# A change to a kernel

A Trainium2 kernel in raw Bass. Each change is traced through the code before it is run; then its result is given, and at the end why.

## The inputs

From the reference program:

~~~python
D_MODEL = 1024
BATCH = 1
SEQ = 512
DEPTH = 1
N_META = 16
BLOCK = 128
META_PAD = BLOCK - N_META
HEAD_DIM = 64
SB_HEADS = (D_MODEL // 2) // HEAD_DIM
RWKV_HEADS = (D_MODEL // 2) // HEAD_DIM
SB_WIDTH = SB_HEADS * HEAD_DIM
RWKV_WIDTH = RWKV_HEADS * HEAD_DIM
MIX_WIDTH = SB_WIDTH + RWKV_WIDTH
D_FF = 2816
W_LORA = 32
A_LORA = 32
G_LORA = 96
N_RWKV_COLS = 3 * RWKV_WIDTH + W_LORA + A_LORA + G_LORA
IN_COLS = 3 * SB_WIDTH + N_RWKV_COLS
RMS_EPS = 1e-6
LNX_EPS = 64e-5
GRID_W = 64
A_HEADS = 4
B_HEADS = 8
NA_ROWS_MAX = 8
NA_COLS = 16
C_HEADS = 8
C_KV_HEADS = 2
WINDOW = 128
T5_BUCKETS = 32
T5_MAX_DIST = 128
N_BRANCH = 3
BRANCH_W = 512
A_COLS = 3 * A_HEADS * 2 * HEAD_DIM
B_COLS = 3 * B_HEADS * HEAD_DIM
C_COLS = (C_HEADS + 2 * C_KV_HEADS) * HEAD_DIM
IN_COLS_2 = A_COLS + B_COLS + C_COLS
EPS = 1e-6
NEG = -1e30
_drawn_inputs = setup_inputs
def setup_inputs(seed=0):
    out = dict(first_inputs(seed))
    for name, value in second_inputs(seed + 1).items():
        if name != "x":
            out[name + "_2"] = value
    return out
def setup_inputs(seed=0):
    import zlib
    import numpy as np
    out = dict(_drawn_inputs(seed))
    spreads = {}
    factors = {'ffn1_norm': 4.651,
     'mix_norm': 2.909,
     'rwkv_w_up': 3.522,
     'rwkv_k_k': 20.167,
     'rwkv_k_a': 2.77,
     'rwkv_lnx_w': 21.291,
     'rwkv_lnx_b': 21.362,
     'ffn2_norm': 6.824,
     'lambda_q2_2': 4.614,
     'lambda_k2_2': 175.288,
     'subln_gain_2': 2.885,
     'sink_logits_2': 66.333,
     'norm_ffn2_2': 3.049}
    for name, (base, spread) in spreads.items():
        noise = np.random.default_rng([zlib.crc32(name.encode()), seed]).standard_normal(out[name].shape)
        drawn = base * np.exp(spread * noise) if base else spread * noise
        out[name] = __import__('jax').numpy.asarray(drawn.astype(out[name].dtype))
    for name, factor in factors.items():
        out[name] = (out[name] * factor).astype(out[name].dtype)
    return out
~~~

## The kernel

This version passes the check below. Parts that the changes do not touch are left out, as marked.

~~~python
import itertools
import math
from contextlib import ExitStack
import numpy as np
import concourse.bass as bass
from concourse import mybir
F32 = mybir.dt.float32
F32R = mybir.dt.float32r
ALU = mybir.AluOpType
ACT = mybir.ActivationFunctionType
AX = mybir.AxisListType
D = 1024
DT = D // 128
NM, SEQ = 16, 512
L = NM + SEQ
HALF = L // 2
DFF = 2816
FT = DFF // 128
HD = 64
# ... lines 20 to 23 left out
CH = 64
# ... lines 25 to 28 left out
NR, NSPLIT = 4, 3
SLOT = 1024
NREL = L + SEQ - 1
FRONT = CH - NM
LP = FRONT + L
VECS = {}
def _vec_columns():
    at = 0
# ... lines 37 to 42 left out
        at += n
    return at
# ... lines 45 to 51 stand in the diff
    + [f"level_{b}" for b in LEVELS])}
C_RESET = C_CHUNK + 64 * len(CHUNK)
NCONST = C_RESET + L
def shape_constants():
    c = np.zeros((128, NCONST), np.float32)
    p, f = np.arange(128)[:, None], np.arange(128)[None, :]
    def put(name, m):
        c[:, CONSTS[name]:CONSTS[name] + 128] = m
# ... lines 60 to 65 stand in the diff
    put("sb_mask", np.where(f == 127, -NEG, np.where(f < p, 0.0, NEG)))
    def put_chunk(name, m):
        c[:, CHUNK[name]:CHUNK[name] + CH] = m
    s, t = p % CH, np.arange(CH)[None, :]
# ... lines 70 to 122 left out
SEMAPHORES = (
    ["load", "cst", "eps", "small", "gate_up", "rows", "stored"]
    + [f"x{k}" for k in range(DT)] + [f"w_in{i}" for i in range(NR)]
    + ["w_hi", "w_lo", "w_used",
# ... lines 127 to 130 left out
       "kn", "lora", "sig", "asig", "ksq", "lw", "ran", "dec", "dinv", "knorm", "am", "kp", "rk", "rkb", "kroot",
       "ends", "chi", "rho", "bonus", "guard", "rec", "kk", "kappa", "kap", "beta",
       "cleared", "scored", "nb", "xc", "fscored", "turned", "bcv", "t1", "tu", "xv", "vh",
# ... lines 134 to 145 stand in the diff
           "g_scaled": ("nb", 9), "g_prod": ("xc", 9), "g_sum": ("t1", 9), "m_lo": ("rs", 9),
           "qk2": ("qk", 8), "v_out2": ("v_out", 5)}
class Waits:
    def __init__(self, engine, sems):
        self.engine, self.sems, self.passed = engine, sems, {}
    def wait_ge(self, name, value):
        if value > self.passed.get(name, 0):
            self.passed[name] = value
            self.engine.wait_ge(self.sems[name], value + GOES_ON.get(name, ("", 0))[1])
def taken_in_turn(takes, slots):
    at = {}
    for i, (name, _) in enumerate(takes):
        at[name] = (i % slots, takes[i - slots][1] if i >= slots else ("load", 0))
    return at
ROOTS = [2, 4, 5, 6, 8, 10, 11, 12]
# ... lines 161 to 165 left out
def mixer_units():
    units = [("a", h, i) for h in range(4) for i in range(4)]
    for p in range(4):
        units += [("b", p, g) for g in range(4)]
        if p == 0:
            units.append(("root", 0, 0))
# ... lines 172 to 182 stand in the diff
    def event(name, *keys):
        made[name] = made.get(name, 0) + 1
        for key in keys:
            count[name, key] = made[name]
    for u, step in mixer_order(units, "PE"):
        kind, h, i = u
        heads = kind in ("a", "b", "c")
        if step == "scores" and kind == "a":
            event("a_z", (u, 0))
        if step == "scores" and heads:
            event("a_z", (u, 1))
        if step == "turn" and kind != "root":
# ... lines 195 to 202 stand in the diff
        if step == "pt" and heads:
            event("a_pt")
            event("a_pt", u)
        if step == "pt" and kind == "fin":
            event("yh", h)
        if step == "exp" and heads:
            event("a_exp", (u, 0))
            event("a_exp", (u, 1))
            if kind == "c":
                event("a_sexp", u)
        if step == "square" and kind == "a":
            event("a_sq", u)
        if step == "yh" and kind in ("b", "c") and i == 3:
# ... lines 216 to 222 stand in the diff
                event("a_min", (u, 0))
                event("a_min", (u, 1))
            event("a_sum", (u, 0))
            event("a_sum", (u, 1))
# ... lines 227 to 230 left out
        if step == "join" and kind in ("a", "b", "c"):
            if kind == "c":
                event("a_den", u)
# ... lines 234 to 240 stand in the diff
            event("yl", (4 if kind == "b" else 8) + h)
    return count
def build(nc, dram, out):
    ctx = ExitStack()
    with ctx:
        S = {name: ctx.enter_context(nc.semaphore("s_" + name)) for name in SEMAPHORES}
# ... lines 247 to 250 left out
        def place(name, at, *shape, dtype=F32):
            n = -(-int(np.prod(shape)) // 8) * 8
            assert at % 8 == 0 and at + n <= total_cols, (name, at, n, total_cols)
            while name in names:
                name += "_"
            names.add(name)
            t = nc.alloc_sbuf_tensor_at(name, [128, *shape], dtype, offset=base + 4 * at)
            return t[tuple(slice(None) for _ in range(len(shape) + 1))], at + n
        X, at = place("X", 0, DT, L)
        WR, at = place("WR", at, NR, SLOT)
        WH, at = place("WH", at, NSPLIT, SLOT, dtype=F32R)
        WL, at = place("WL", at, NSPLIT, SLOT, dtype=F32R)
        CST, at = place("CST", at, NCONST)
        VEC, at = place("VEC", at, NVEC)
        RT, at = place("RT", at, L)
        TMP, at = place("TMP", at, 4, L)
        SM, at = place("SM", at, 64)
        ENDS, at = place("ENDS", at, 4, 1 + SEQ // CH)
        EPSV = SM[:, 62:64]
        RCOL = SM[:, 56:61]
        AT_N = at
        NHI, at = place("NHI", at, DT, L, dtype=F32R)
        NLO, at = place("NLO", at, DT, L, dtype=F32R)
        FREE = at
        ACC, _ = place("ACC", (total_cols - L) // 8 * 8, L)
        HH, at = place("HH", FREE, FT, L, dtype=F32R)
        HL, at = place("HL", at, FT, L, dtype=F32R)
        PS = ctx.enter_context(nc.psum_tensor("PS", [128, 8, 512], F32))
        bias_rows = nc.dram_tensor("bias_rows", [2, 12, NREL], F32).ap()
        Y, KEEP = place("Y", FREE, DT, L)
        QK, at = place("QK", KEEP, 8, L)
        V, at = place("V", at, 5, 512)
        AT_RKV = at
        GAP = AT_RKV - KEEP
        CHANNELS, at = place("CHANNELS", KEEP, GAP + 12 * LP)
        RKV = CHANNELS[:, GAP:].rearrange("p (a n) -> p a n", a=12)
        WA, at = place("WA", at, L)
        XG, AFTER_XG = place("XG", at, L)
        RAW, _ = place("RAW", AFTER_XG, 2, L + 1)
        LORA, _ = place("LORA", AFTER_XG + 4 * L, 2, 512)
        KEEPS, at = place("KEEPS", AT_N, 4, 1344)
        PROD, at = place("PROD", at, 1344)
        RENEW, at = place("RENEW", at, 1344)
        assert at <= FREE
        AFTER, _ = place("AFTER", AFTER_XG, 1792)
        TURNED = [TMP.rearrange("p a n -> p (a n)")[:, 0:1792], AFTER]
        KAPPA, BETA = (CHANNELS[:, 4 * LP * i:4 * LP * (i + 1)].rearrange("p (a n) -> p a n", a=4) for i in range(2))
        LORA_G, at = place("LORA_G", KEEP + 8 * LP, 512)
        ST, at = place("ST", at, 2, 4, HD)
        assert at <= AT_RKV
        BOTH = CHANNELS[:, 0:2 * GAP].rearrange("p (w n) -> p w n", w=2)
        KROOT, _ = place("KROOT", AFTER_XG + 4 * L + 1024, HALF)
        BONUS, AFTER_BONUS = place("BONUS", AFTER_XG, 4, L)
        DEC, at = place("DEC", AT_N, 4, L)
        T, at = place("T", at, 12, L)
# ... lines 306 to 308 left out
        KAPPA_T, BETA_T = KAPPA[:, :, FRONT:LP], BETA[:, :, FRONT:LP]
        chunk_homes = []
        flat_tmp = TMP.rearrange("p a n -> p (a n)")
        def chunk_home(s, at, small):
# ... lines 313 to 316 left out
            if small is None:
                rest = []
# ... lines 319 to 321 left out
            else:
                rest = [flat_tmp[:, small + 256 * i:small + 256 * i + 256].rearrange("p (a n) -> p a n", a=4)
# ... lines 324 to 326 left out
        at = chunk_home(0, AT_N, None)
        at = chunk_home(1, at, None)
        at = chunk_home(2, at, 0)
        assert at <= FREE
        at = chunk_home(3, AFTER_BONUS, 768)
# ... lines 332 to 340 stand in the diff
        VA, at = place("VA", at, 5, 512)
        VB, at = place("VB", at, 5, 512)
        VC, AFTER_V = place("VC", at, 5, 128)
        ROWS, at = place("ROWS", AFTER_V, 2, NREL)
        HOT, at = place("HOT", at, NREL)
        TAB, at = place("TAB", at, 12)
        WIN, at = place("WIN", at, NREL)
        YL, at = place("YL", AFTER_V, 12, SEQ, dtype=F32R)
        VT, _ = place("VT", AFTER_V + 8 * SEQ - 64, 4, L)
        OA, _ = place("OA", AFTER_V + 8 * SEQ, 16, 128)
        VMB, at = place("VMB", at, 6, 128)
        STAT, at = place("STAT", at, 6, 5, 2)
        NSINK, at = place("NSINK", at, NH)
        NORMS, at = place("NORMS", at, 4, 16)
        SQUARED, at = place("SQUARED", at, 128)
# ... lines 356 to 362 stand in the diff
        assert at <= AFTER_V
        P, at = place("P", AT_N, 6, L)
        PT, at = place("PT", at, 2, 896)
        HANK, at = place("HANK", at, 2, 912)
        BIAS, at = place("BIAS", at, 3, 544)
        assert at <= FREE
        SINK = SM[:, 8:16]
        def cst(name, rows=128, cols=128):
            return CST[0:rows, CONSTS[name]:CONSTS[name] + cols]
        def vec(name, i=0, lo=0, hi=128):
            return VEC[lo:hi, VECS[name] + i:VECS[name] + i + 1]
        def pcols(pair, R, lo=0, hi=128):
# ... lines 375 to 388 left out
        U = unit_places(dram)
        scale = HD ** -0.5
        def ffn_takes(f):
            s = FFN[f][5]
            takes = []
# ... lines 394 to 399 left out
        def heads_takes(root, sem):
            first = [(("head", sem, 0), (sem, 1)), (("root", root), ("rt", ROOTS[root]))]
            return first + [(("head", sem, i), (sem, i + 1)) for i in range(1, 8)]
        def qk2_made(i):
            return ("qk2", i + 1 + min(max(i - 7, 0), 12))
        def value_takes(name, copies, sem):
            return [((name, x), (sem, copies)) for x in range(3)]
        prep_order = [("lora", 0, 0), ("lora", 0, 1), ("ss",), ("lora", 1, 0), ("lora", 1, 1), ("ksp", 0), ("lora", 2, 0),
                      ("lora", 2, 1), ("ksp", 1), ("lora", 3, 0), ("lora", 3, 1), ("ksp", 2), ("ksp", 3), ("bs", 0),
# ... lines 409 to 414 stand in the diff
        takes = []
# ... lines 416 to 425 stand in the diff
        takes += [(("head", "qk2", i), qk2_made(i)) for i in range(8, 21)]
        takes += [(("b_t", x), ("v_out2", 13)) for x in range(4)]
        takes += [(("head", "qk2", i), qk2_made(i)) for i in range(21, 26)] + value_takes("c_v", 18, "v_out2")
        takes += [(("lam",), ("lam", 3))]
        pair_of.update(taken_in_turn(takes, 4))
        takes = []
# ... lines 432 to 437 left out
            return [(("h", f, m), ("h_lo", FT * f + m + 1)) for m in range(FT)]
        def square_tmp(s):
# ... lines 440 to 446 stand in the diff
        takes += square_tmp(6) + ffn_tmp(3) + square_tmp(7)
        tmp_of = taken_in_turn(takes, 4)
# ... lines 449 to 452 left out
        units = mixer_units()
        count = mixer_counts(units)
        heads_of = [u for u in units if u[0] in ("a", "b", "c")]
        place_of = {u: k for k, u in enumerate(heads_of)}
        fin_after = {u: sum(v in place_of for v in units[:units.index(u)]) for u in units if u[0] == "fin"}
        after_fin = {u: v for v, u in zip(units, units[1:]) if v[0] == "fin"}
        def ahead(u, n):
            k = place_of[u] - n
            return heads_of[k] if k >= 0 else None
# ... lines 462 to 465 left out
        def pe_product(e, q, pair_name, parts, halves, R, done, ready=None):
# ... lines 467 to 469 left out
            for name, n in parts:
                i = U[name]
                q.wait_ge("w_lo", i + 1)
                wh, wl = WH[:, i % NSPLIT, :], WL[:, i % NSPLIT, :]
                for k in range(n):
                    if ready:
                        q.wait_ge(*ready(kt))
                    hi, lo = halves(kt)
# ... lines 478 to 522 left out
        def act_split(e, q, i):
            if i < len(plan):
                w = plan[i][1].shape[1]
                q.wait_ge(f"w_in{i % NR}", 16 * (i // NR + 1))
                q.wait_ge("w_used", i - NSPLIT + 1)
                e.activation(WH[:, i % NSPLIT, 0:w], WR[:, i % NR, 0:w], ACT.Copy).then_inc(S["w_hi"], 1)
        def dve_split(e, q, i):
            if i < len(plan):
                w = plan[i][1].shape[1]
                q.wait_ge("w_hi", i + 1)
                e.tensor_tensor(WL[:, i % NSPLIT, 0:w], WR[:, i % NR, 0:w],
                                WH[:, i % NSPLIT, 0:w].bitcast(F32), ALU.subtract).then_inc(S["w_lo"], 1)
# ... lines 535 to 734 left out
        for kind, p in ("z", 0), ("z", 1), ("t", 0), ("z", 2), ("v", 0), ("t", 1), ("z", 3), ("v", 1), ("t", 2), ("v", 2), ("t", 3), ("v", 3):
# ... lines 736 to 893 left out
                e.tensor_tensor_scan(RAN, CST[:, C_RESET:C_RESET + L], SIG, 0.0, ALU.mult, ALU.add).then_inc(S["ran"], 1)
# ... lines 895 to 1090 left out
        def four(bank, w=64):
# ... lines 1092 to 1119 left out
        def dve_rwkv(e, q):
            for c, k in mixed_order:
# ... lines 1122 to 1129 left out
                if k == 1:
# ... lines 1131 to 1137 left out
                    ident = CST[:, CHUNK["ident"]:CHUNK["ident"] + CH].unsqueeze(1).broadcast_to([128, 8, CH])
# ... lines 1139 to 1150 left out
                if k == 13:
                    q.wait_ge("ks", c + 1)
                    q.wait_ge("vh", c + 1)
                    e.tensor_tensor(RS, four(chunk_bank["ks", c][0]), VH, ALU.add).then_inc(S["rs"], 1)
                if k == 15:
                    q.wait_ge("updated", c + 1)
                    e.tensor_tensor(STT, four(chunk_bank["update", c][0]), ST[:, c % 2], ALU.add).then_inc(S["grown"], 1)
                    q.wait_ge("grown", c + 1)
                    q.wait_ge("outs", c - 1)
                    e.tensor_tensor(ST[:, 1 - c % 2], STT, ENDS[:, :, c:c + 1].broadcast_to([128, 4, HD]),
                                    ALU.mult).then_inc(S["state"], 1)
        def pool_rwkv(e, q):
            q.wait_ge("rho", 4)
            for c, k in mixed_order:
                NB, XC, TU, BCV, LT, PM, VH = chunk_homes[c % 4]
                if 3 <= k < 13 and k % 2 == 1:
                    x = (k - 3) // 2
                    q.wait_ge("nb", c + 1)
# ... lines 1169 to 1258 stand in the diff
        def row_bank(i):
            return 2 * pair_of["brow", i // 2][0] + i % 2
        grid_tiles = ([slice(0, NM)] + [slice(NM + 128 * t, NM + 128 * t + 128) for t in range(4)]
# ... lines 1262 to 1375 left out
        def probs(u, x):
            kind, h, i = u
            if kind == "a":
                return P[:, p_slot(u) + x, :]
            total = NM + 128 * blocks_of(u)
            return P[:, p_slot(u):p_slot(u) + 2, :].rearrange("p a n -> p (a n)")[:, x * total:(x + 1) * total]
        def parts_of(u, x):
            w = 128 * blocks_of(u)
            return (slice(0, w), slice(w, w + NM)) if x == 0 else (slice(NM, NM + w), slice(0, NM))
# ... lines 1385 to 1391 stand in the diff
            return NORMS[:, 0, place_of[u]:place_of[u] + 1]
        def window_of(u):
# ... lines 1394 to 1397 left out
        def halves_of_heads(p):
            return [slice(HD * x, HD * x + HD) for x in range(2)]
        def value_tile(u, x, y):
            kind, h, i = u
            if kind == "c":
                g = h // 2
                return VC[:, 1 + max(i - 1, 0) + y, HD * g:HD * g + HD]
            cols = slice(128 * h + HD * x, 128 * h + HD * x + HD)
            if i in (0, 3):
                return VB[:, 1 + (2 if i == 3 else 0) + y, cols]
            return VBO[:, i - 1 + y, cols]
        def pe_mixers(e, q):
# ... lines 1410 to 1412 left out
            for u, step in mixer_order(units, "PE"):
                kind, h, i = u
# ... lines 1415 to 1421 stand in the diff
                    if kind == "a":
                        e.transpose(PS[0:NM, 5, 384:512], P[:, slot, 0:NM], cst("ident"))
# ... lines 1424 to 1436 left out
                if step == "turn" and kind == "fin":
                    q.wait_ge("f_scl", count["f_scl", u])
                    q.wait_ge("a_pt", 2 * fin_after[u])
                    if u in after_fin:
                        q.wait_ge("yl", count["yl", after_fin[u][1]])
                    for y in range(4):
                        last = e.transpose(PS[:, 4, 128 * y:128 * y + 128], OA[:, 4 * h + y, :], cst("ident"))
                    last.then_inc(S["a_turn"], 1)
# ... lines 1445 to 1453 stand in the diff
                            last = e.matmul(o, PT[:, slot, 128 * y:128 * y + 128], VA[:, 1 + y, 128 * h:128 * h + 128],
# ... lines 1455 to 1476 stand in the diff
                        for half in range(2):
                            cols = slice(half * HALF, (half + 1) * HALF)
                            if ahead(u, 1):
                                done = "a_sum" if half else "a_min"
                                q.wait_ge(done, count[done, (ahead(u, 1), 1)])
# ... lines 1482 to 1487 left out
                    else:
                        before = ahead(u, 1 if ahead(u, 2)[0] == "a" and ahead(u, 1)[0] == "a" else 2)
                        q.wait_ge("a_sum", count["a_sum", (before, 1)])
# ... lines 1491 to 1496 left out
        def act_mixers(e, q):
            for u, step in mixer_order(units, "ACT"):
                kind, h, i = u
                heads = kind in ("a", "b", "c")
                if step == "pt" and heads:
                    slot, n = place_of[u] % 2, blocks_of(u)
# ... lines 1503 to 1515 left out
                if step == "pt" and kind == "fin":
                    q.wait_ge("a_turn", count["a_turn", u])
                    q.wait_ge("lam", 5)
                    e.activation(YH[:, h, :], PS[:, 4, :], ACT.Copy, scale=SM[:, 5:6]).then_inc(S["yh"], 1)
                if step == "exp" and heads:
                    for x in range(2):
# ... lines 1522 to 1524 left out
                        e.activation(p, p, ACT.Exp, bias=stat(u, 0, x), scale=-1.0, accum_out=into).then_inc(S["a_exp"], 1)
                    if kind == "c":
                        q.wait_ge("a_sink", count["a_sink", u])
                        e.activation(stat(u, 3, 0, 2), stat(u, 3, 0, 2), ACT.Exp).then_inc(S["a_sexp"], 1)
                if step == "square" and kind == "a":
                    k = place_of[u]
                    q.wait_ge("a_y", count["a_y", u])
                    if ahead(u, 1):
# ... lines 1533 to 1544 stand in the diff
            q.wait_ge("a_z", count["a_z", (u, 0 if kind == "a" else 1)])
            if ahead(u, 3):
                q.wait_ge("a_turn", count["a_turn", ahead(u, 3)])
            if kind == "a":
                strip, loaded = strip_of(u)
                q.wait_ge(*loaded)
                for half in range(2):
                    cols = slice(half * HALF, (half + 1) * HALF)
                    bias = backwards(strip, 527 + 128 * i - half * HALF, [(1, HALF)])
                    q.wait_ge("a_z", count["a_z", (u, half)])
                    for x in range(2):
                        if half:
                            q.wait_ge("a_min", count["a_min", (u, x)])
# ... lines 1558 to 1567 left out
            if kind == "c":
# ... lines 1569 to 1572 left out
                for x in range(2):
                    head = 2 * h + x
                    part = parts_of(u, x)[1]
# ... lines 1576 to 1579 left out
                for x in range(2):
                    q.wait_ge("a_min", count["a_min", (u, x)])
                    part = parts_of(u, x)[0]
                    e.tensor_tensor_reduce(probs(u, x)[:, part], PS[:, banks[x], part],
                                           backwards(strip, 448 * x + 383 - skip, [(1, w)]), -1.0, stat(u, 1, x),
                                           ALU.add, ALU.min, stat(u, 0, x)).then_inc(S["a_sum"], 1)
                q.wait_ge("a_sum", count["a_sum", (u, 1)])
                e.tensor_tensor(stat(u, 3, 0, 2), stat(u, 0, 0, 2), SINK[:, 2 * h:2 * h + 2],
                                ALU.add).then_inc(S["a_sink"], 1)
        def dve_mixers(e, q):
# ... lines 1590 to 1592 left out
            for u, step in mixer_order(units, "DVE"):
                kind, h, i = u
                heads = kind in ("a", "b", "c")
# ... lines 1596 to 1611 stand in the diff
                    q.wait_ge("a_sq", 16)
                    e.tensor_tensor(NORMS[:, 2, :], NORMS[:, 0, :], NORMS[:, 0, :], ALU.mult).then_inc(S["vr_sum"], 1)
                    q.wait_ge("vr_sum", 1)
                    e.scalar_tensor_tensor(out=NORMS[:, 2, :], in0=NORMS[:, 2, :], scalar=128 * EPS,
                                           in1=NORMS[:, 1, :], op0=ALU.mult, op1=ALU.add).then_inc(S["vr_sum"], 1)
                if step == "soft" and kind == "fin":
                    oa = OA[:, 4 * h:4 * h + 4, :]
                    by = NORMS[:, 3, 4 * h:4 * h + 4]
                    by = bass.AP(tensor=by.tensor, offset=by.offset, ap=[list(by.ap[0]), [1, 4], [0, 128]])
                    q.wait_ge("vr_inv", 1)
                    e.tensor_tensor(oa, oa, by, ALU.mult).then_inc(S["f_scl"], 1)
                if step == "join" and kind == "a":
                    slot = p_slot(u)
                    q.wait_ge("a_exp", count["a_exp", (u, 1)])
                    e.reciprocal(stat(u, 4, 1), stat(u, 2, 1)).then_inc(S["a_inv"], 1)
                    q.wait_ge("lam", 4)
                    q.wait_ge("a_inv", count["a_inv", u])
# ... lines 1629 to 1631 left out
                    e.scalar_tensor_tensor(out=P[:, slot, :], in0=P[:, slot + 1, :], scalar=stat(u, 3, 1),
                                           in1=P[:, slot, :], op0=ALU.mult, op1=ALU.add).then_inc(S["a_scl"], 1)
                if step == "join" and kind in ("b", "c"):
                    q.wait_ge("a_exp", count["a_exp", (u, 1)])
                    if kind == "c":
                        q.wait_ge("a_sexp", count["a_sexp", u])
                        e.tensor_tensor(stat(u, 2, 0, 2), stat(u, 2, 0, 2), stat(u, 3, 0, 2),
# ... lines 1639 to 1644 stand in the diff
                if step == "finlo" and kind == "fin":
                    q.wait_ge("yh", count["yh", h])
                    e.scalar_tensor_tensor(out=YL[:, h, :], in0=PS[:, 4, :], scalar=SM[:, 5:6],
                                           in1=YH[:, h, :].bitcast(F32), op0=ALU.mult,
                                           op1=ALU.subtract).then_inc(S["yl"], 1)
                if step == "yl" and kind in ("b", "c") and i == 3:
                    k = (4 if kind == "b" else 8) + h
# ... lines 1652 to 1662 stand in the diff
            if s >= 2:
                before = ("a", s - 2, 3) if s < 6 else ("c", s - 6, 3)
                q.wait_ge("a_sum", count["a_sum", (before, 1)])
# ... lines 1666 to 1675 left out
        def sync_bias(e, q, b):
            if b >= 3:
                q.wait_ge("a_sum", count["a_sum", (("b", (b - 3) // 4, (b - 3) % 4), 1)])
            slot = BIAS[:, b % 3, 0:1]
# ... lines 1680 to 1895 left out
    def put(name, cols):
        vecs[:cols.shape[0], VECS[name]:VECS[name] + cols.shape[1]] = cols
# ... lines 1898 to 1927 left out
    for n, at in (("a", 0), ("b", 1536)):
# ... lines 1929 to 1942 left out
        first = min(max(c - 8, 0), 48)
        at = 8 * (first - SEEN[g])
# ... lines 1945 to 1947 left out
def kernel(**inputs):
# ... lines 1949 to 1952 left out
    dram = {k: nc.dram_tensor(f"in_{k}", v.shape, F32, kind="ExternalInput").ap() for k, v in arrays.items()}
# ... lines 1954 to 1958 left out
~~~

## The check

Each version is built for the chip and then run in the instruction-level simulator with its race detector on. The run must end, and the outputs must be finite and agree with the reference within bounds. A version can fail by a data race, a semaphore race, a deadlock, NaN or inf, wrong values, a read of memory that it has not written, or a refusal by the build. The simulator fills memory that was never written with NaN and refuses most reads of bytes that still belong to an earlier tile.

## Change 1, to the kernel above

~~~diff
--- before.py
+++ after.py
@@ -45,7 +45,7 @@
 NVEC = _vec_columns()
 LEVELS = [2, 4, 8, 16, 32]
 CONSTS = {name: 128 * i for i, name in enumerate(
-    ["ident", "ones", "pair_ones", "sb_mask", "head_of", "of_head_0", "of_head_1", "of_head_2", "of_head_3"])}
+    ["ident", "ones", "pair_ones", "sb_mask", "head_of", "of_head_0", "of_head_1", "of_head_2", "of_head_3", "center"])}
 C_CHUNK = 128 * len(CONSTS)
 CHUNK = {name: C_CHUNK + 64 * i for i, name in enumerate(
     ["neg_strict", "incl", "strict", "incl_again", "first_t", "first_u", "ident", "ident_again"]
@@ -60,6 +60,7 @@
     put("ident", p == f)
     put("ones", 1)
     put("pair_ones", p // CH == f // CH)
+    put("center", (p == f) - (p // CH == f // CH) / CH)
     put("head_of", f % 32 == 2 * (f // 32) + p // CH)
     for i in range(4):
         put(f"of_head_{i}", p % 32 == 2 * i + f // CH)
@@ -134,12 +135,12 @@
        "lt", "half", "pm", "corner", "ks", "rs", "solved", "sa", "updated", "outs", "grown", "state", "yb",
        "y_hi", "y_lo",        "rowc", "lam",
               "hank0", "hank1", "rpb0", "rpb1", "rpb2", "bias",
-       "v_moved", "v_turn", "a_min", "a_sink", "a_sq", "a_yt", "f_scl"])
+       "v_moved", "v_turn", "a_min", "a_sink", "a_sq", "f_scl"])
 GOES_ON = {"m1": ("lora", 8), "m2": ("knorm", 5), "gated": ("rkb", 4), "a_z": ("sb_z", 24),
            "a_turn": ("sb_turn", 32), "a_val": ("sb_val", 4), "brow": ("xv", 9), "mean": ("sig", 4), "csq": ("asig", 4),
            "sdev": ("ksq", 4), "a_exp": ("sb_keep", 24), "a_sexp": ("tanh", 2), "a_pt": ("sb_pt", 32),
            "vr_root": ("dinv", 4), "g_sig": ("bcv", 18), "m_hi": ("vh", 9),
-           "yh": ("kroot", 1), "cen": ("kn", 1), "srec": ("lw", 0), "nt1": ("ran", 4), "nt2": ("am", 4),
+           "yh": ("kroot", 1), "over": ("kn", 1), "srec": ("lw", 0), "nt1": ("ran", 4), "nt2": ("am", 4),
            "fin": ("kp", 4), "a_sum": ("sb_scan", 8), "vr_sum": ("sb_diff", 8),
            "a_y": ("rk", 4), "a_den": ("chi", 4), "a_inv": ("rho", 4), "a_scl": ("bonus", 4),
            "a_nl": ("guard", 1), "vr_inv": ("rec", 1), "yl": ("ends", 4),
@@ -172,11 +173,11 @@
         elif p < 3:
             units += [("fin", 2 * p - 2, 0), ("fin", 2 * p - 1, 0)]
     return units + [("c", p, i) for p in range(4) for i in range(4)]
-STEPS = {"PE": [(3, "turn"), (4, "values"), (6, "yturn"), (0, "scores")],
-         "ACT": [(3, "pt"), (1, "exp"), (5, "square"), (7, "yh")],
-         "DVE": [(5, "out"), (1, "soft"), (2, "join"), (3, "finlo"), (7, "yl")]}
+STEPS = {"PE": [(3, "turn"), (4, "values"), (0, "scores")],
+         "ACT": [(3, "pt"), (1, "exp"), (5, "square"), (5, "yh")],
+         "DVE": [(5, "out"), (1, "soft"), (2, "join"), (3, "finlo"), (5, "yl")]}
 def mixer_order(units, engine):
-    return [(units[r - late], step) for r in range(len(units) + 7) for late, step in STEPS[engine]
+    return [(units[r - late], step) for r in range(len(units) + 5) for late, step in STEPS[engine]
             if 0 <= r - late < len(units)]
 def mixer_counts(units):
     count, made = {}, {}
@@ -195,8 +196,6 @@
             event("a_turn", u)
         if step == "values" and heads:
             event("a_val", u)
-        if step == "yturn" and kind in ("b", "c"):
-            event("a_yt", u)
     for u, step in mixer_order(units, "ACT"):
         kind, h, i = u
         heads = kind in ("a", "b", "c")
@@ -216,7 +215,7 @@
             event("yh", (4 if kind == "b" else 8) + h)
     for u, step in mixer_order(units, "DVE"):
         kind, h, i = u
-        if step == "out" and kind in ("a", "b", "c"):
+        if step == "out" and kind == "a":
             event("a_y", u)
         if step == "soft" and kind in ("a", "b", "c"):
             if kind in ("a", "c"):
@@ -234,7 +233,9 @@
             event("a_inv", u)
             if kind == "a":
                 event("a_nl", u)
-                event("a_scl", u)
+            else:
+                event("a_scl")
+            event("a_scl", u)
         if step == "finlo" and kind == "fin":
             event("yl", h)
         if step == "yl" and kind in ("b", "c") and i == 3:
@@ -332,9 +333,8 @@
         assert at <= (total_cols - L) // 8 * 8
         RS, SA = (flat_tmp[:, 1536 + 256 * i:1792 + 256 * i].rearrange("p (a n) -> p a n", a=4) for i in range(2))
         STT, _ = place("STT", KEEP + 8 * LP + 1024, 4, HD)
-        CEN, at = place("CEN", AFTER_BONUS, 2, L)
-        SQ2, at = place("SQ2", at, 2, L)
-        MEAN, at = place("MEAN", at, 2, L)
+        CEN, at = place("CEN", AFTER_BONUS, 4, L)
+        HROOT, _ = place("HROOT", at, 128)
         YHI, _ = place("YHI", KEEP, DT, L, dtype=F32R)
         YLO, _ = place("YLO", AT_RKV, DT, L, dtype=F32R)
         QK2, at = place("QK2", FREE, 22, L)
@@ -356,7 +356,6 @@
         assert at <= total_cols
         flat = TMP.rearrange("p a n -> p (a n)")
         VBO = flat[:, 0:1536].rearrange("p (a n) -> p a n", a=3)
-        O = flat[:, 1536:1792].rearrange("p (a n) -> p a n", a=2)
         YH, at = place("YH", FREE, 12, SEQ, dtype=F32R)
         MH, at = place("MH", at, DT, SEQ, dtype=F32R)
         ML, at = place("ML", at, DT, SEQ, dtype=F32R)
@@ -409,6 +408,7 @@
                       ("bs", 1), ("bs", 2), ("bs", 3)]
         free_of_prep = {"lora": lambda c, x: (("sig", "asig")[x], c + 1), "ss": lambda: ("kroot", 1),
                         "ksp": lambda c: ("kk", c + 1), "bs": lambda c: ("bonus", c + 1)}
+        PARTED = 3
         pair_of = taken_in_turn(
             ffn_takes(0) + heads_takes(1, "qk") + value_takes("in_v", 5, "v_out")
             + [(("shift", i), ("sh_raw", i + 1)) for i in range(14)], 4)
@@ -416,10 +416,7 @@
         takes = [(name, free_of_prep[name[0]](*name[1:])) for name in prep_order]
         pair_of.update(taken_in_turn(takes, 4))
         takes = []
-        for g in range(2):
-            for name, sem in (("m1", "mean"), ("m2", "sdev"), ("ggate", "fin")):
-                takes += [((name, c), (sem, c + 1)) for c in (2 * g, 2 * g + 1)]
-        takes += [(("w_out", m), ("w_added", m + 1)) for m in range(DT)]
+        takes += [(("w_out", m), ("w_added", m + 1)) for m in range(PARTED, DT)]
         takes += ffn_takes(1) + [(("root", 3), ("rt", ROOTS[3]))] + ffn_takes(2)
         takes += heads_takes(5, "qk2") + value_takes("a_v", 5, "v_out2")
         takes += [(("brow", x), ("rowc", 3)) for x in range(2)]
@@ -440,7 +437,7 @@
             return [(("sq", s, k), ("acc", 7 * s + k)) for k in range(1, DT)]
         takes = square_tmp(0) + ffn_tmp(0) + square_tmp(1) + [(("shift", i), ("sh_mix", i + 1)) for i in range(14)]
         takes += square_tmp(2) + ffn_tmp(1) + square_tmp(3) + square_tmp(4) + ffn_tmp(2) + square_tmp(5)
-        takes += [(("kept", x), ("a_yt", 32)) for x in range(4)]
+        takes += [(("kept", x), ("a_val", 48)) for x in range(4)]
         for m in range(DT):
             takes += [(("g", m, 0), ("g_sum", 2 * m + 1)), (("g", m, 1), ("g_sum", 2 * m + 2)),
                       (("g", m, 2), ("m_lo", m + 1))]
@@ -1169,90 +1166,124 @@
                     q.wait_ge("half", pm_at[c, x - 1] if x else 0)
                     q.wait_ge("lt", pm_at[c, x] - 1)
                     e.tensor_tensor(LT, NB[:, :, 0], chunk_const(f"level_{LEVELS[x]}"), ALU.mult).then_inc(S["lt"], 1)
-        steps_6 = [(y, c) for g in range(2) for y in range(6) for c in (2 * g, 2 * g + 1)]
-        def across(e, pair, lhs, rhs):
-            return e.matmul(PS[:, 2 * pair, 0:SEQ], lhs, rhs, start=True, stop=True)
+        CEN_BANK, GATE_BANK, SUM_BANK = (0, 2, 4, 6), (5, 7, 5, 7), 7
+        PART_BANK = (1, 3, 0)
+        def out_bank(name, m):
+            return PART_BANK[m] if name == "w_out" and m < PARTED else 2 * pair_of[name, m][0]
+        def pe_out_part(e, q, m, k, first):
+            i = U["w_out", m]
+            q.wait_ge("w_lo", i + 1)
+            q.wait_ge("y_lo", k + 1)
+            wh, wl = WH[:, i % NSPLIT, 128 * k:128 * k + 128], WL[:, i % NSPLIT, 128 * k:128 * k + 128]
+            hi, lo = YHI[:, k, NM:L], YLO[:, k, NM:L]
+            o = PS[:, out_bank("w_out", m), :]
+            e.matmul(o, wh, hi, start=first, stop=False, skip_group_check=True)
+            e.matmul(o, wh, lo, start=False, stop=False, skip_group_check=True)
+            return e.matmul(o, wl, hi, start=False, stop=k == DT - 1, skip_group_check=True)
         def pe_head_norm(e, q):
-            for y, c in steps_6:
-                yt = Y[:, 4 + c, NM:L]
-                if y == 0:
-                    pair, free = pair_of["m1", c]
-                    q.wait_ge("yb", 8)
-                    q.wait_ge("state", 9)
-                    q.wait_ge(*free)
-                    across(e, pair, cst("pair_ones"), yt).then_inc(S["m1"], 1)
-                if y == 2:
-                    pair, free = pair_of["m2", c]
-                    q.wait_ge("csq", c + 1)
-                    q.wait_ge(*free)
-                    across(e, pair, cst("pair_ones"), SQ2[:, c % 2, NM:L]).then_inc(S["m2"], 1)
-                if y == 4:
-                    pair, free = pair_of["ggate", c]
-                    q.wait_ge("gate_up", 16)
-                    q.wait_ge(*free)
-                    across(e, pair, LORA_G[0:96, 128 * c:128 * c + 128], XG[0:96, NM:L]).then_inc(S["gated"], 1)
+            q.wait_ge("yb", 8)
+            q.wait_ge("state", 9)
+            for c in range(4):
+                e.matmul(PS[:, CEN_BANK[c], :], cst("center"), Y[:, 4 + c, NM:L], start=True,
+                         stop=True).then_inc(S["m1"], 1)
+            for c in range(4):
+                q.wait_ge("csq", c + 1)
+                for a in range(4):
+                    last = e.matmul(PS[32 * a:32 * a + 32, SUM_BANK, 0:128], cst("head_of")[:, 32 * c:32 * c + 32],
+                                    TMP[:, c, NM + 128 * a:NM + 128 * a + 128], start=c == 0, stop=c == 3)
+            last.then_inc(S["m2"], 1)
+            for k in range(4):
+                pe_out_part(e, q, 0, k, k == 0)
+            q.wait_ge("mean", 4)
+            q.wait_ge("srec", 1)
+            for c in range(4):
+                for a in range(4):
+                    rows = slice(32 * a, 32 * a + 8)
+                    last = e.matmul(PS[:, CEN_BANK[a], 128 * c:128 * c + 128], cst(f"of_head_{c}")[rows, :],
+                                    HROOT[rows, :], start=c == 0, stop=True, skip_group_check=True)
+            last.then_inc(S["over"], 1)
+            q.wait_ge("gate_up", 16)
+            q.wait_ge("sdev", 1)
+            for c in range(4):
+                if c == 2:
+                    for k in range(4):
+                        pe_out_part(e, q, 1, k, k == 0)
+                    q.wait_ge("nt1", 4)
+                    for k in range(4):
+                        pe_out_part(e, q, 2, k, k == 0)
+                if c >= 2:
+                    q.wait_ge("fin", c - 1)
+                e.matmul(PS[:, GATE_BANK[c], :], LORA_G[0:96, 128 * c:128 * c + 128], XG[0:96, NM:L], start=True,
+                         stop=True).then_inc(S["gated"], 1)
         def act_head_norm(e, q):
+            act_split(e, q, U["w_out", 2])
+            q.wait_ge("state", 9)
+            for c in range(4):
+                q.wait_ge("m1", c + 1)
+                e.activation(TMP[:, c, NM:L], PS[:, CEN_BANK[c], :], ACT.Square).then_inc(S["csq"], 1)
+            for c in range(4):
+                e.activation(CEN[:, c, NM:L], PS[:, CEN_BANK[c], :], ACT.Copy, scale=vec("lnx_w", c)).then_inc(S["mean"], 1)
+            q.wait_ge("m2", 1)
+            e.activation(HROOT, PS[:, SUM_BANK, 0:128], ACT.Sqrt, bias=EPSV[:, 1:2], scale=1.0 / HD).then_inc(S["sdev"], 1)
+            for c in range(4):
+                q.wait_ge("fin", c + 1)
+                e.activation(YHI[:, 4 + c, NM:L], Y[:, 4 + c, NM:L], ACT.Copy).then_inc(S["y_hi"], 1)
+        def dve_head_norm(e, q):
+            dve_split(e, q, U["w_out", 2])
             q.wait_ge("outs", 8)
             q.wait_ge("state", 9)
+            for k in range(4):
+                e.tensor_copy(YHI[:, k, NM:L], Y[:, k, NM:L]).then_inc(S["y_hi"], 1)
+                q.wait_ge("y_hi", k + 1)
+                e.tensor_tensor(YLO[:, k, NM:L], Y[:, k, NM:L], YHI[:, k, NM:L].bitcast(F32),
+                                ALU.subtract).then_inc(S["y_lo"], 1)
+            q.wait_ge("sdev", 1)
+            e.reciprocal(HROOT, HROOT).then_inc(S["srec"], 1)
+            q.wait_ge("over", 1)
             for c in range(4):
-                e.activation(YHI[:, c, NM:L], Y[:, c, NM:L], ACT.Copy).then_inc(S["y_hi"], 1)
-            for y, c in steps_6:
-                i, yt = c % 2, Y[:, 4 + c, NM:L]
-                if y == 1:
-                    q.wait_ge("m1", c + 1)
-                    q.wait_ge("fin", c - 1)
-                    e.activation(MEAN[:, i, NM:L], PS[:, 2 * pair_of["m1", c][0], 0:SEQ], ACT.Copy,
-                                 scale=1.0 / HD).then_inc(S["mean"], 1)
-                if y == 2:
-                    q.wait_ge("cen", c + 1)
-                    e.activation(SQ2[:, i, NM:L], CEN[:, i, NM:L], ACT.Square).then_inc(S["csq"], 1)
-                if y == 3:
-                    q.wait_ge("m2", c + 1)
-                    e.activation(MEAN[:, i, NM:L], PS[:, 2 * pair_of["m2", c][0], 0:SEQ], ACT.Sqrt, bias=EPSV[:, 1:2],
-                                 scale=1.0 / HD).then_inc(S["sdev"], 1)
-                if y == 4:
-                    q.wait_ge("fin", c + 1)
-                    e.activation(YHI[:, 4 + c, NM:L], yt, ACT.Copy).then_inc(S["y_hi"], 1)
-        def dve_head_norm(e, q):
-            for c in range(4):
-                q.wait_ge("y_hi", c + 1)
-                e.tensor_tensor(YLO[:, c, NM:L], Y[:, c, NM:L], YHI[:, c, NM:L].bitcast(F32),
+                part = CEN[:, c, NM:L].rearrange("p (a n) -> p a n", a=4)
+                e.tensor_tensor(part, part, PS[:, 0:8:2, 128 * c:128 * c + 128], ALU.mult).then_inc(S["nt1"], 1)
+            def finish(c):
+                q.wait_ge("nt1", c + 1)
+                e.scalar_tensor_tensor(out=CEN[:, c, NM:L], in0=CEN[:, c, NM:L], scalar=vec("lnx_b", c),
+                                       in1=BONUS[:, c, NM:L], op0=ALU.add, op1=ALU.add).then_inc(S["nt2"], 1)
+                q.wait_ge("nt2", c + 1)
+                q.wait_ge("gated", c + 1)
+                e.tensor_tensor(Y[:, 4 + c, NM:L], CEN[:, c, NM:L], PS[:, GATE_BANK[c], :], ALU.mult).then_inc(S["fin"], 1)
+            def rest(c):
+                q.wait_ge("y_hi", 4 + c + 1)
+                e.tensor_tensor(YLO[:, 4 + c, NM:L], Y[:, 4 + c, NM:L], YHI[:, 4 + c, NM:L].bitcast(F32),
                                 ALU.subtract).then_inc(S["y_lo"], 1)
-            for y, c in steps_6:
-                i, yt = c % 2, Y[:, 4 + c, NM:L]
-                if y == 2:
-                    q.wait_ge("mean", c + 1)
-                    e.tensor_tensor(CEN[:, i, NM:L], yt, MEAN[:, i, NM:L], ALU.subtract).then_inc(S["cen"], 1)
-                if y == 4:
-                    q.wait_ge("sdev", c + 1)
-                    e.reciprocal(MEAN[:, i, NM:L], MEAN[:, i, NM:L]).then_inc(S["srec"], 1)
-                    q.wait_ge("srec", c + 1)
-                    e.scalar_tensor_tensor(out=CEN[:, i, NM:L], in0=CEN[:, i, NM:L], scalar=vec("lnx_w", c),
-                                           in1=MEAN[:, i, NM:L], op0=ALU.mult, op1=ALU.mult).then_inc(S["nt1"], 1)
-                    q.wait_ge("nt1", c + 1)
-                    e.scalar_tensor_tensor(out=CEN[:, i, NM:L], in0=CEN[:, i, NM:L], scalar=vec("lnx_b", c),
-                                           in1=BONUS[:, c, NM:L], op0=ALU.add, op1=ALU.add).then_inc(S["nt2"], 1)
-                    q.wait_ge("nt2", c + 1)
-                    q.wait_ge("gated", c + 1)
-                    e.tensor_tensor(yt, CEN[:, i, NM:L], PS[:, 2 * pair_of["ggate", c][0], 0:SEQ], ALU.mult).then_inc(S["fin"], 1)
-                if y == 5:
-                    q.wait_ge("y_hi", 4 + c + 1)
-                    e.tensor_tensor(YLO[:, 4 + c, NM:L], yt, YHI[:, 4 + c, NM:L].bitcast(F32),
-                                    ALU.subtract).then_inc(S["y_lo"], 1)
+            finish(0)
+            finish(1)
+            rest(0)
+            finish(2)
+            rest(1)
+            finish(3)
+            rest(2)
+            rest(3)
         def pe_out(e, q, name, halves, ready):
-            for m in range(DT):
+            parted = PARTED if name == "w_out" else 0
+            for k in range(4, DT):
+                for m in range(parted):
+                    last = pe_out_part(e, q, m, k, False)
+                    if k == DT - 1:
+                        last.then_inc(S["w_used"], 1)
+            for m in range(parted, DT):
                 pe_product(e, q, (name, m), [((name, m), DT)], halves, REAL, "w_used", ready if m == 0 else None)
         def act_out(e, q, name, gain, s, first):
             for m in range(DT):
-                act_split(e, q, U[name, m] + 2)
+                if name != "w_out" or m > 0:
+                    act_split(e, q, U[name, m] + 2)
                 q.wait_ge("w_added", first + m + 1)
                 act_gained(e, q, gain, m, REAL)
                 act_square(e, q, s, m, REAL)
         def dve_out(e, q, name, gain, ng, first):
             for m in range(DT):
-                dve_split(e, q, U[name, m] + 2)
+                if name != "w_out" or m > 0:
+                    dve_split(e, q, U[name, m] + 2)
                 q.wait_ge("w_used", U[name, m] + 1)
-                e.tensor_tensor(X[:, m, NM:L], PS[:, 2 * pair_of[name, m][0], 0:SEQ], X[:, m, NM:L],
+                e.tensor_tensor(X[:, m, NM:L], PS[:, out_bank(name, m), 0:SEQ], X[:, m, NM:L],
                                 ALU.add).then_inc(S["w_added"], 1)
                 dve_gained(e, q, ng, gain, m, REAL)
         row_parts = [(i, 512 * i, min(512, NREL - 512 * i)) for i in range(3)]
@@ -1385,7 +1416,15 @@
         def score_banks(u):
             return [0, 1] if u[0] == "a" else [2 * (place_of[u] % 2) + x for x in range(2)]
         def out_of(u):
-            return PS[:, 6 + place_of[u] % 2 if u[0] == "a" else 6, 0:128]
+            kind, h, i = u
+            return PS[:, 6 + place_of[u] % 2, 0:128] if kind == "a" else PS[:, 6 + h % 2, 128 * i:128 * i + 128]
+        def out_free(u):
+            kind, h, i = u
+            if kind == "a":
+                return ("a_y", count["a_y", ahead(u, 2)] if ahead(u, 2) else 0)
+            if kind == "b" and h < 2:
+                return ("a_y", 15 + h)
+            return ("yl", count["yl", (4 if kind == "b" else 8) + h - 2])
         def stat(u, field, x, n=1):
             return STAT[:, place_of[u] % 6, field, x:x + n]
         def l_first(u):
@@ -1415,7 +1454,7 @@
                 heads = kind in ("a", "b", "c")
                 if step == "turn" and heads:
                     slot, n = p_slot(u), blocks_of(u)
-                    q.wait_ge(*(("a_scl", count["a_scl", u]) if kind == "a" else ("a_exp", count["a_exp", (u, 1)])))
+                    q.wait_ge("a_scl", count["a_scl", u])
                     q.wait_ge("a_pt", 2 * place_of[u])
                     if u in after_fin:
                         q.wait_ge("yl", count["yl", after_fin[u][1]])
@@ -1445,9 +1484,7 @@
                 if step == "values" and heads:
                     slot, n, o = place_of[u] % 2, blocks_of(u), out_of(u)
                     q.wait_ge("a_pt", count["a_pt", u])
-                    before = ahead(u, 2 if kind == "a" or ahead(u, 1)[0] == "a" else 1)
-                    if before:
-                        q.wait_ge("a_y", count["a_y", before])
+                    q.wait_ge(*out_free(u))
                     if kind == "a":
                         e.matmul(o, PT[0:NM, slot, 768:896], VA[0:NM, 0, 128 * h:128 * h + 128], start=True, stop=False)
                         for y in range(n):
@@ -1455,22 +1492,14 @@
                                             start=False, stop=y == n - 1)
                     else:
                         q.wait_ge("v_moved", 64)
-                        e.matmul(o, PT[0:2 * NM, slot, 768:896], VMB[0:2 * NM, h if kind == "b" else 4 + h // 2, :],
-                                 start=True, stop=False)
-                        for x in range(2):
-                            for y in range(n):
+                        e.matmul(o, VMB[0:2 * NM, h if kind == "b" else 4 + h // 2, :], PT[0:2 * NM, slot, 768:896],
+                                 start=True, stop=False, skip_group_check=True)
+                        for y in range(n):
+                            for x, rows in enumerate(halves_of_heads(h)):
                                 at = 256 * x + 128 * y if kind == "b" else 384 * x + 128 * y
-                                last = e.matmul(o[:, HD * x:HD * x + HD], PT[:, slot, at:at + 128], value_tile(u, x, y),
-                                                start=False, stop=x == 1 and y == n - 1)
+                                last = e.matmul(o[rows], value_tile(u, x, y), PT[:, slot, at:at + 128], start=False,
+                                                stop=y == n - 1, skip_group_check=True)
                     last.then_inc(S["a_val"], 1)
-                if step == "yturn" and kind in ("b", "c"):
-                    q.wait_ge("a_y", count["a_y", u])
-                    if u == ("b", 0, 0):
-                        q.wait_ge("a_y", 16)
-                    elif i == 0:
-                        q.wait_ge("yl", count["yl", (4 if kind == "b" else 8) + h - 1])
-                    e.transpose(PS[:, 7, 128 * i:128 * i + 128], O[:, place_of[u] % 2, :],
-                                cst("ident")).then_inc(S["a_yt"], 1)
                 if step == "scores" and heads:
                     banks = score_banks(u)
                     if kind == "a":
@@ -1533,12 +1562,12 @@
                         q.wait_ge("a_sq", count["a_sq", ahead(u, 1)])
                     e.activation(SQUARED, OA[:, k, :], ACT.Square, accum_out=NORMS[:, 1, k:k + 1]).then_inc(S["a_sq"], 1)
                 if step == "yh" and kind in ("b", "c") and i == 3:
-                    q.wait_ge("a_yt", count["a_yt", u])
+                    q.wait_ge("a_val", count["a_val", u])
                     if kind == "b":
                         e.activation(YH[:, 4 + h, :].rearrange("p (r c) -> p c r", r=8),
-                                     PS[:, 7, :].rearrange("p (c r) -> p c r", r=8), ACT.Copy).then_inc(S["yh"], 1)
+                                     PS[:, 6 + h % 2, :].rearrange("p (c r) -> p c r", r=8), ACT.Copy).then_inc(S["yh"], 1)
                     else:
-                        e.activation(YH[:, 8 + h, :], PS[:, 7, :], ACT.Copy).then_inc(S["yh"], 1)
+                        e.activation(YH[:, 8 + h, :], PS[:, 6 + h % 2, :], ACT.Copy).then_inc(S["yh"], 1)
         def dve_soft(e, q, u):
             kind, h, i = u
             banks, slot = score_banks(u), p_slot(u)
@@ -1596,16 +1625,6 @@
                 if step == "out" and kind == "a":
                     q.wait_ge("a_val", count["a_val", u])
                     e.tensor_copy(OA[:, place_of[u], :], out_of(u)).then_inc(S["a_y"], 1)
-                if step == "out" and kind in ("b", "c"):
-                    k = place_of[u]
-                    q.wait_ge("a_val", count["a_val", u])
-                    q.wait_ge("a_inv", count["a_inv", u])
-                    if ahead(u, 2)[0] != "a":
-                        q.wait_ge("a_yt", count["a_yt", ahead(u, 2)])
-                    by = stat(u, 4, 0, 2)
-                    by = bass.AP(tensor=by.tensor, offset=by.offset, ap=[list(by.ap[0]), [1, 2], [0, HD]])
-                    e.tensor_tensor(O[:, k % 2, :].rearrange("p (x d) -> p x d", x=2),
-                                    out_of(u).rearrange("p (x d) -> p x d", x=2), by, ALU.mult).then_inc(S["a_y"], 1)
                 if step == "soft" and heads:
                     dve_soft(e, q, u)
                 if step == "soft" and kind == "root":
@@ -1639,6 +1658,9 @@
                                         ALU.add).then_inc(S["a_den"], 1)
                         q.wait_ge("a_den", count["a_den", u])
                     e.reciprocal(stat(u, 4, 0, 2), stat(u, 2, 0, 2)).then_inc(S["a_inv"], 1)
+                    q.wait_ge("a_inv", count["a_inv", u])
+                    for x in range(2):
+                        e.tensor_scalar(probs(u, x), probs(u, x), stat(u, 4, x), None, ALU.mult).then_inc(S["a_scl"], 1)
                 if step == "finlo" and kind == "root":
                     q.wait_ge("vr_root", 1)
                     e.reciprocal(NORMS[:, 3, :], NORMS[:, 2, :]).then_inc(S["vr_inv"], 1)
@@ -1652,11 +1674,11 @@
                     q.wait_ge("yh", count["yh", k])
                     if kind == "b":
                         e.tensor_tensor(YL[:, k, :].rearrange("p (r c) -> p c r", r=8),
-                                        PS[:, 7, :].rearrange("p (c r) -> p c r", r=8),
+                                        PS[:, 6 + h % 2, :].rearrange("p (c r) -> p c r", r=8),
                                         YH[:, k, :].bitcast(F32).rearrange("p (r c) -> p c r", r=8),
                                         ALU.subtract).then_inc(S["yl"], 1)
                     else:
-                        e.tensor_tensor(YL[:, k, :], PS[:, 7, :], YH[:, k, :].bitcast(F32),
+                        e.tensor_tensor(YL[:, k, :], PS[:, 6 + h % 2, :], YH[:, k, :].bitcast(F32),
                                         ALU.subtract).then_inc(S["yl"], 1)
         def sync_strip(e, q, kind, h):
             s = h if kind == "a" else 4 + h
~~~

### Trace

1. Inventory, in the diff's order.
- CONSTS gains "center": CST grows by 128 columns, and `put("center", ...)` fills it.
- Semaphore `a_yt` goes; `cen` becomes `over` on `("kn", 1)`.
- STEPS loses "yturn"; "yh" and "yl" move from 7 to 5; `mixer_order` runs to `len(units) + 5`.
- `a_y` counts only "a" units; `a_scl` counts two per b/c unit.
- CEN becomes four rows, HROOT is new, and SQ2, MEAN and O go.
- `PARTED = 3`; the takes for m1, m2, ggate and `w_out` 0 to 2 leave `pair_of`; "kept" waits `("a_val", 48)`.
- The head norm is rewritten on banks 0, 2, 4, 6 (CEN_BANK), 5 and 7 (gates), 7 (sums) and 1, 3, 0 (PART_BANK).
- `pe_out`, `act_out` and `dve_out` handle three parted tiles.
- `out_of`, `out_free`, the values matmuls, yh/yl banks and the probability scaling change for b/c.

2. The constant. `(p == f) - (p // CH == f // CH) / CH` gives 1 - 1/64 on the diagonal and -1/64 inside the 64-block. It is symmetric, so lhsT is right, and both values are exact.

Space: known columns up to FREE are 4224+4096+3072+3072+2640+528+2112+64+40+8448 = 28296, plus NVEC. The mixer phase adds 11616+2560+2560+640+6144+768+64+64+128 = 24544, plus NSINK. That is 52840 columns, or 211360 bytes, plus VEC and NSINK. 208 KiB is 212992 bytes, leaving 1632 bytes (408 columns) for those two and `base`. The lines fixing NVEC, NH and `total_cols` are left out, so this stays open as a small risk. CEN plus HROOT need 2240 columns where CEN, SQ2 and MEAN took 3168.

3. Head norm, first half. PE waits `yb` 8 and `state` 9, then writes banks 0, 2, 4, 6. ACT squares each after `m1` c+1 into TMP. PE waits `csq` c+1 and writes `PS[32 * a:32 * a + 32, SUM_BANK, 0:128]`. For c=0, a=0 column j of `head_of` picks j == p // 64, rows 0 and 1; for c=3 it picks rows 6 and 7. Does start at c=0 disturb other groups? The Trainium skill's PSUM page says a first matmul clears bits per bank and quadrant, and each a owns one quadrant. Rows 8 to 31 get zeros, so sqrt(0+eps) is finite.

4. HROOT: ACT writes it after `m2` 1 (`sdev` 1), DVE inverts it (`srec` 1), and PE waits `mean` 4 and `srec` 1. "over" matmuls: c=0 uses start in each of banks 0, 2, 4, 6; c=1 to 3 find cleared bits in their columns and overwrite. Do different row tiles share a bank? a=0 writes bank 0, a=1 bank 2, a=2 bank 4, a=3 bank 6: never. DVE reads `PS[:, 0:8:2, 128 * c:...]` after `over` 1, matching block a to bank 2a, with one PSUM input.

5. Gates: c=0 in bank 5; c=1 in bank 7 after `sdev` 1, when ACT's sum read is complete; c=2 in bank 5 after `fin` 1; c=3 in bank 7 after `fin` 2. Part m=2 enters bank 0 only after `nt1` 4. DVE `finish(2)` wants `gated` 3, which needs `fin` 1, already given. `y_hi` takes 4 increments from DVE and then 4 from ACT, each ACT one behind `fin`, hence behind DVE's four. No cycle.

6. Parted output tiles. Let i0 = U["w_out", 0]. `act_split` and `dve_split` of i0+2 move before the norm, and `if name != "w_out" or m > 0` skips the duplicate. PE adds k=4..7 for m=0, 1, 2 in banks 1, 3, 0, with `w_used` reaching i0+1, i0+2, i0+3. Part bits at m=0: nothing else starts in bank 1. Bank 0 gets start at k=0 of m=2, and nothing between touches it. Accumulation is sound.

7. What frees bank 0 next? PE continues with `for m in range(parted, DT): pe_product(...)`, m=3 first. Its pair comes from `takes = []` followed by `for m in range(PARTED, DT)`, so ("w_out", 3) is item 0. `taken_in_turn` gives it `(0 % 4, ("load", 0))`: pair 0, free at `load` 0, which `wait_ge` drops because 0 is never above the value already passed. `out_bank("w_out", 3)` is 2 * 0 = bank 0.

Bank 0 still holds tile m=2, which DVE reads in `e.tensor_tensor(X[:, m, NM:L], PS[:, out_bank(name, m), 0:SEQ], ...)` at m=2, giving `w_added` 3.

8. Does the weight wait order them? pe_product waits `w_lo` i0+4. That comes from `dve_split(U["w_out", 1] + 2)`, at the top of DVE's m=1 trip. DVE then still has to do: wait `w_used` i0+2, add m=1, dve_gained, split i0+4, wait `w_used` i0+3, add m=2. So `w_lo` i0+4 precedes the bank 0 read. On ACT, `act_split` of i0+3 needs only `w_added` 1 through the m=0 trip. `ready` is None for m=3, and `y_lo` says nothing about the X adds. The opening lines of pe_product are left out; the visible take carries no wait on `w_added` 3. PE's first matmul for m=3 is thus unordered with DVE's read of bank 0, on all quadrants. Tiles 4, 5 and 6 go to banks 2, 4 and 6 and miss banks 1 and 3; only m=3 collides.

9. Mixers. `out_free`: ("b", 0) waits `a_y` 15 (place 14, bank 6), ("b", 1) waits 16 (bank 7), ("b", 2) waits `yl` of key 4, ("c", 0) key 6, ("c", 3) key 9. Each names the last reader of its bank. Unit i's start clears bits of the bank but not earlier columns' data, and those groups are complete. The swapped operands give [dims, queries], with lhsT [128, 64] and output rows 0:64 or 64:128.

10. Scaling: DVE waits `a_exp` (u,1) and `a_inv`, multiplies both `probs(u, x)`, and gives two `a_scl`; mixer_counts makes two events, and PE waits the second. `a_val` totals 16+16+16 = 48, matching "kept". ACT "yh" at round u+5 follows PE values at u+4, so there is no cycle.

11. Weighing. The norm arithmetic, bank plan inside the norm and mixer counts hold; the space sum is tight but probably fits. The bank 0 reuse follows from printed lines on every schedule: the three parted tiles left the rotation, so tile 3 takes bank 0 with no wait while tile 2 may be unread. The race detector should report PE's write against DVE's read; wrong values would only follow. The forecast is a data race in PSUM bank 0.

Verdict before the run: it fails with a data race (chance of passing: 7 in 100).

### Result

The version failed with a data race.

~~~text
PsumBankConflict: PSUM bank conflict (core 0): DVE READ(PS) and the earlier PE WRITE(PS) both use PSUM bank 0, partitions 0-31, and nothing orders them: the earlier instruction is PE instruction #6840 and engine DVE is only synchronized with PE instructions through #6828.
Prior Instruction I-11529 :  PE Matmult out=[dt.float32@PS_set:[[4096, 128], [1, 512]]] in=[dt.float32r@YHI_107_set+1600:[[4224, 128], [1, 512]], dt.float32r@WL_52_set+1408:[[3072, 128], [1, 128]]] start_tensor_calc=False stop_tensor_calc=False tile_size=(128, 128) tile_position=(0, 0) 
Current Instruction I-23207 : DVE TensorTensor wait:S[s_w_used]>=97 out=[dt.float32@X_49_set+1072:[[4224, 128], [1, 512]]] in=[dt.float32@PS_set:[[4096, 128], [1, 512]], dt.float32@X_49_set+1072:[[4224, 128], [1, 512]]] op=AluOpType.add  update:S[s_w_added]++1
~~~

## Trying a fix

Steps 7 and 8 found it: X+1072 is DVE's add of `m` = 2 (`w_used` 97), WL+1408 is tile 3's `k` = 3. A repair must hold PE for `w_added` 3; `pe_out` can do that without left-out lines.

~~~diff
--- before.py
+++ after.py
@@ -1270,4 +1270,6 @@
                     if k == DT - 1:
                         last.then_inc(S["w_used"], 1)
+            if parted:
+                q.wait_ge("w_added", parted)
             for m in range(parted, DT):
                 pe_product(e, q, (name, m), [((name, m), DT)], halves, REAL, "w_used", ready if m == 0 else None)
~~~

`w_added` 3 comes from DVE's add of tile 2, so tile 3 enters bank 0 after that read. The add needs `w_used` of tile 2, which PE gave, and weight splits that need at most `w_used` of tile 1, so no cycle forms. Tiles 4 to 6 use banks freed by `nt1` 4. No space or count changes. The main risk is a second fault in the rewritten mixers, which the first one hid. Chance of passing: 77 in 100.

The patched version passed the check.

The run confirms that the added wait removes the conflict: values agree and no deadlock arises; the patched version was not run on a chip. It cures the fault with exactly the order needed, `w_added` 3, the add that reads tile 2. The overlap that it removes, of tile 3's matmuls with that add, is the fault itself. The take of `("w_out", PARTED)` in `pair_of` could carry the same wait, provided that `pe_product` waits for its take's event in the lines left out. Holding tile 3 was not the only repair, as the "must" above has it: tile 3 could take a bank that is free by then, such as bank 2, and the later tile that takes bank 0 would wait for `w_added` 3.

## Why change 1 failed

The rule, from the Trainium skill's PSUM page and the message: two engines on one bank and quadrant need an order. In the passing kernel all eight `w_out` tiles were in the rotation, where each take waited for the event that freed its pair: `sdev` or `fin` for tiles 0 to 3, and an earlier `w_added` for tiles 4 to 7.

On a chip. The page gives PSUM_COLLISION with wrong reads, and tile 3's first matmul may overwrite tile 2 before it is added.

The trace in hindsight. Steps 7 and 8 decided it. Step 8 has one slip: `act_split` of i0+3 "needs only `w_added` 1"; it also waits `w_in` for that weight, which changes nothing. Its wait for `w_used` i0+1 is already covered by `w_added` 1. Step 2's space sum left NVEC, NH and `total_cols` open; the build reached the simulator, so that doubt is settled. Step 8 rested on the unseen opening of `pe_product`, so step 11 claimed too much with "follows from printed lines on every schedule"; the message confirms no order there.

The patched version keeps the norm's bank map and the mixer changes and its outputs agree, so steps 3 to 6, 9 and 10 are supported in the simulator.

To carry over. When some tiles leave a rotating PSUM allocation for fixed banks, check which bank the rotation's first entries take, since they carry no free-wait, and whether a fixed tile there has been read.
